# A change to a kernel

A Trainium2 kernel in Tile for eight cores. Each change is traced through the code before it is run; then its result is given, and at the end why.

## The inputs

From the reference program:

~~~python
D_MODEL = 1024
BATCH = 1
SEQ = 1024
DEPTH = 2
N_MIXERS = 2
N_LAYERS_A = (DEPTH + 1) // 2
N_LAYERS_B = DEPTH // 2
D_FF = 4 * D_MODEL
EPS = 1e-6
CHUNK = 128
A_WIDTH = 2 * D_MODEL
A_GROUPS = 8
A_GROUP_DIM = A_WIDTH // A_GROUPS
B_HEADS = 16
B_HEAD_DIM = D_MODEL // B_HEADS
Q_BLOCK = 128
kernel_name = "hybrid_gmlp_stickbreaking_trunk"
_drawn_inputs = setup_float32
def setup_float32(seed: int = 0) -> dict:
    key = jax.random.key(0)
    ks = jax.random.split(key, 16)
    f32 = jnp.float32
    def nrm(k, shape, scale):
        return jax.random.normal(k, shape, f32) * scale
    x = jax.random.normal(ks[0], (BATCH, SEQ, D_MODEL), f32)
    norm_mix_pre = 1.0 + nrm(ks[1], (DEPTH, D_MODEL), 0.02)
    norm_mix_post = 1.0 + nrm(ks[2], (DEPTH, D_MODEL), 0.02)
    norm_ffn_pre = 1.0 + nrm(ks[3], (DEPTH, D_MODEL), 0.02)
    norm_ffn_post = 1.0 + nrm(ks[4], (DEPTH, D_MODEL), 0.02)
    a_w_in = nrm(ks[5], (N_LAYERS_A, D_MODEL, 2 * A_WIDTH), D_MODEL ** -0.5)
    a_v_g = 1.0 + nrm(ks[6], (N_LAYERS_A, A_WIDTH), 0.02)
    a_v_b = nrm(ks[7], (N_LAYERS_A, A_WIDTH), 0.02)
    a_w_s = nrm(ks[8], (N_LAYERS_A, A_GROUPS, CHUNK, CHUNK), CHUNK ** -0.5)
    a_b_s = 1.0 + nrm(ks[9], (N_LAYERS_A, A_GROUPS, CHUNK), 0.01)
    a_w_out = nrm(ks[10], (N_LAYERS_A, A_WIDTH, D_MODEL), A_WIDTH ** -0.5)
    b_w_qkv = nrm(ks[11], (N_LAYERS_B, D_MODEL, 3 * D_MODEL), D_MODEL ** -0.5)
    b_w_out = nrm(ks[12], (N_LAYERS_B, D_MODEL, D_MODEL), D_MODEL ** -0.5)
    mlp_w1 = nrm(ks[13], (DEPTH, D_MODEL, D_FF), D_MODEL ** -0.5)
    mlp_w2 = nrm(ks[14], (DEPTH, D_FF, D_MODEL), D_FF ** -0.5)
    return {"x": x, "norm_mix_pre": norm_mix_pre, "norm_mix_post": norm_mix_post,
            "norm_ffn_pre": norm_ffn_pre, "norm_ffn_post": norm_ffn_post,
            "a_w_in": a_w_in, "a_v_g": a_v_g, "a_v_b": a_v_b, "a_w_s": a_w_s,
            "a_b_s": a_b_s, "a_w_out": a_w_out, "b_w_qkv": b_w_qkv, "b_w_out": b_w_out,
            "mlp_w1": mlp_w1, "mlp_w2": mlp_w2}
def setup_float32(seed=0):
    import zlib
    import numpy as np
    out = dict(_drawn_inputs(seed))
    spreads = {}
    factors = {'norm_mix_post': 2.898,
     'norm_ffn_pre': 3.342,
     'norm_ffn_post': 10.38,
     'a_v_g': 33.901,
     'a_v_b': 33.476,
     'a_b_s': 49.698}
    for name, (base, spread) in spreads.items():
        noise = np.random.default_rng([zlib.crc32(name.encode()), seed]).standard_normal(out[name].shape)
        drawn = base * np.exp(spread * noise) if base else spread * noise
        out[name] = __import__('jax').numpy.asarray(drawn.astype(out[name].dtype))
    for name, factor in factors.items():
        out[name] = (out[name] * factor).astype(out[name].dtype)
    return out
def setup_inputs():
    return {k: jnp.asarray(v).astype(jnp.bfloat16) for k, v in setup_float32(0).items()}
~~~

## The kernel

This version passes the check below.

~~~python
import contextlib
from concourse import bass, mybir
BF = mybir.dt.bfloat16
F32 = mybir.dt.float32
I32 = mybir.dt.int32
ACT = mybir.ActivationFunctionType
ALU = mybir.AluOpType
EPS = 1e-6
GROUP = [list(range(8))]
AXES = ("core_a", "core_b", "hbm")
NP = 4
PT = 256
OT = 32
def input_shard_spec():
    return {
        "a_v_g": (None, AXES),
        "a_v_b": (None, AXES),
        "a_w_s": (None, AXES, None, None),
        "a_b_s": (None, AXES, None),
        "a_w_out": (None, AXES, None),
        "mlp_w1": (None, None, AXES),
        "mlp_w2": (None, AXES, None),
        "b_w_out": (None, AXES, None),
    }
DELTA = {}
class Plan:
    def __init__(self, slots):
        self.tasks = []
        self.filler = None
        self.group = "start"
        self.slots = {k: [0.0] * n for k, n in slots.items()}
    def add(self, eng, dur, fn, deps=(), prio=5.0, acq=(), rel=(), lat=None, tab=None):
        name = fn.__qualname__ if fn is not None else "-"
        name = [n for n in name.split(".") if n not in ("<locals>", "fn", "_body")][-1]
        prio += DELTA.get(self.group, 0.0) + DELTA.get(self.group + "." + name, 0.0)
        t = dict(group=self.group, name=name, eng=eng, dur=dur, fn=fn, deps=[d for d in deps if d is not None], prio=prio, acq=acq, rel=rel,
                 lat=lat, tab=tab, id=len(self.tasks), end=None)
        self.tasks.append(t)
        return t
    def run(self):
        free, todo, order, table, sent = {}, list(self.tasks), [], None, ()
        while todo:
            best = None
            for t in todo:
                ok = True
                ready = 0.0
                for d in t["deps"]:
                    if d["end"] is None:
                        ok = False
                        break
                    lat = d["lat"] if d["lat"] is not None else (0.13 if d["eng"] == t["eng"] else 0.25)
                    ready = max(ready, d["end"] + (0.0 if d["eng"] == t["eng"] == "pe" else lat))
                if not ok:
                    continue
                for r in t["acq"]:
                    if not self.slots[r]:
                        ok = False
                        break
                    ready = max(ready, min(self.slots[r]) + 0.25)
                if not ok:
                    continue
                if t["eng"] == "dma" and t["deps"] and t["deps"][-1] is sent:
                    best = ((), max(ready, free.get("dma", 0.0)), t, "dma", t["dur"])
                    break
                if t["eng"] == "any":
                    sa, sd = max(ready, free.get("act", 0.0)), max(ready, free.get("dve", 0.0))
                    eng, dur = ("act", sc(t["dur"])) if sa + sc(t["dur"]) <= sd + ve(t["dur"]) else ("dve", ve(t["dur"]))
                else:
                    eng, dur = t["eng"], t["dur"] and t["dur"] + (1.3 if t["tab"] and t["tab"] != table else 0.0)
                est = max(ready, free.get(eng, 0.0))
                if dur is None:
                    dur = max(0.4, free.get("dma", 0.0) - est) + 0.35
                key = (int(est * 10 + 0.5), t["prio"], t["id"])
                if best is None or key < best[0]:
                    best = (key, est, t, eng, dur)
            _, est, t, eng, dur = best
            sent = t if t["dur"] is None else None
            if t["eng"] == "any":
                t["any"] = eng
            t["eng"], t["dur"] = eng, dur
            table = t["tab"] or table
            for r in t["acq"]:
                self.slots[r].remove(min(self.slots[r]))
            t["end"] = est + t["dur"]
            free[t["eng"]] = t["end"]
            for r in t["rel"]:
                self.slots[r].append(t["end"])
            todo.remove(t)
            order.append((est, t["id"], t))
        self.length = max(t["end"] for t in self.tasks)
        last = 2.5
        for t in sorted((t for t in self.tasks if t["eng"] == "pe"), key=lambda t: t["end"]):
            gap = t["end"] - t["dur"] - last
            if gap > 0.7 and t["group"] != "fin3":
                n = int(0.5 * (gap - 0.2) / 0.066)
                order.append((t["end"] - t["dur"] - 0.01, -1, dict(fn=lambda n=n: self.filler(n))))
            last = t["end"]
        for _, _, t in sorted(order, key=lambda o: (o[0], o[1])):
            if "any" in t:
                t["fn"](t["any"])
            elif t["fn"] is not None:
                t["fn"]()
def pe(cols):
    return cols / 1950.0 + 0.01
def sc(n):
    return 0.06 + n * 0.00083
def ve(n, rate=1.0):
    return 0.065 + n * 0.00104 * rate
def kernel(tc, ins, outs):
    nc = tc.nc
    out = outs[0]
    with contextlib.ExitStack() as es:
        es.enter_context(tc.manual_schedule())
        _body(tc, nc, ins, out, es)
def _body(tc, nc, ins, out, es):
    const = es.enter_context(tc.sbuf_pool(name="const", bufs=1))
    wp = es.enter_context(tc.sbuf_pool(name="wp", bufs=1))
    act = es.enter_context(tc.sbuf_pool(name="act", bufs=1))
    sm = es.enter_context(tc.sbuf_pool(name="sm", bufs=4))
    ps = es.enter_context(tc.psum_pool(name="ps", bufs=1))
    xin = []
    def load_x(c):
        t = act.tile([128, 1024], BF, name="xin", tag="xin", bufs=9)
        nc.sync.dma_start(out=t[:], in_=ins["x"][0, 128 * c:128 * c + 128, :])
        xin.append(t)
    load_x(0)
    load_x(1)
    pid = nc.partition_id()
    w_in = ins["a_w_in"][0].rearrange("(k p) n -> p k n", p=128)
    wv = wp.tile([128, 8, 256], BF, name="wv")
    nc.sync.dma_start(out=wv[:], in_=w_in[:, :, bass.ds(pid * 256 + 2048, 256)])
    gn = const.tile([64, 128], BF, name="gn")
    for n, key in enumerate(("norm_mix_pre", "norm_ffn_pre", "norm_mix_post", "norm_ffn_post")):
        nc.scalar.dma_start(out=gn[16 * n:16 * n + 16, :], in_=ins[key].rearrange("i (b p) -> (i b) p", p=128))
    load_x(2)
    load_x(3)
    for c in range(4, 8):
        load_x(c)
    wu = wp.tile([128, 8, 256], BF, name="wu")
    nc.sync.dma_start(out=wu[:], in_=w_in[:, :, bass.ds(pid * 256, 256)])
    xow = act.tile([128, 1024], BF, name="xow", tag="xin", bufs=9)
    for p in range(NP):
        nc.sync.dma_start(out=xow[OT * p:OT * p + OT, :], in_=ins["x"][0, bass.ds(pid * OT + PT * p, OT), :])
    wsn = const.tile([128, 128], BF, name="wsn")
    nc.sync.dma_start(out=wsn[:], in_=ins["a_w_s"][0, 0])
    vg = const.tile([128, 256], BF, name="vg")
    nc.sync.dma_start(out=vg[:], in_=ins["a_v_g"][0, :].partition_broadcast(128))
    r2l = const.tile([2, 256], BF, name="r2l")
    nc.vector.memset(r2l[:], 1.0)
    nc.sync.dma_start(out=r2l[0:1, :], in_=ins["a_v_b"][0:1, :])
    r2r = const.tile([2, 256], BF, name="r2r")
    for c in range(2):
        nc.sync.dma_start(out=r2r[1:2, 128 * c:128 * c + 128], in_=ins["a_b_s"][0, 0:1, :])
    woa = wp.tile([128, 2, 1024], BF, name="woa")
    nc.sync.dma_start(out=woa[:], in_=ins["a_w_out"][0].rearrange("(k p) n -> p k n", p=128))
    wf = [wp.tile([128, 8192], BF, name=f"wf{i}", tag=f"wf{i}", bufs=1) for i in range(2)]
    w1 = [w[:, 0:4096].rearrange("p (k n) -> p k n", k=8) for w in wf]
    w2 = [w[:, 4096:8192].rearrange("p (k n) -> p k n", k=4) for w in wf]
    wqkv = wp.tile([128, 8, 3, 128], BF, name="wqkv")
    wob = wp.tile([128, 1024], BF, name="wob")
    wq3 = ins["b_w_qkv"][0].rearrange("(k p) n -> p k n", p=128)
    def after(t, src):
        nc.vector.tensor_copy(out=t, in_=src)
    def load_part(dst, dram, src):
        after(dst[0:1, 0, 0:1], src)
        nc.sync.dma_start(out=dst, in_=dram)
    def load_w1(i, half, src):
        sl = slice(4 * half, 4 * half + 4)
        load_part(w1[i][:, sl, :], ins["mlp_w1"][i].rearrange("(k p) n -> p k n", p=128)[:, sl, :], src)
    def load_w2(i, half, src):
        sl = slice(2 * half, 2 * half + 2)
        load_part(w2[i][:, sl, :], ins["mlp_w2"][i].rearrange("(k p) n -> p k n", p=128)[:, sl, :], src)
    def load_qkv(n, src):
        load_part(wqkv[:, :, n, :], wq3[:, :, bass.ds(pid * 128 + 1024 * n, 128)], src)
    def load_wob(src):
        after(wob[0:1, 0:1], src)
        nc.sync.dma_start(out=wob[:], in_=ins["b_w_out"][0])
    ident = const.tile([128, 128], BF, name="ident")
    nc.gpsimd.memset(ident[:], 0.0)
    nc.gpsimd.affine_select(out=ident[:], in_=ident[:], compare_op=ALU.not_equal, fill=1.0, base=0,
                            pattern=[[-1, 128]], channel_multiplier=1)
    tri = const.tile([128, 128], BF, name="tri")
    nc.gpsimd.memset(tri[:], 1.0)
    nc.gpsimd.affine_select(out=tri[:], in_=tri[:], compare_op=ALU.is_ge, fill=0.0, base=0,
                            pattern=[[1, 128]], channel_multiplier=-1)
    negm = const.tile([128, 128], BF, name="negm")
    nc.gpsimd.memset(negm[:], 0.0)
    nc.gpsimd.affine_select(out=negm[:], in_=negm[:], compare_op=ALU.is_gt, fill=-30000.0, base=0,
                            pattern=[[-1, 128]], channel_multiplier=1)
    ones_c = const.tile([128, 1], BF, name="ones_c")
    nc.vector.memset(ones_c[:], 1.0)
    avg = const.tile([128, 1], BF, name="avg")
    nc.vector.memset(avg[:], 1.0 / 1024.0)
    avgs = const.tile([128, 128], BF, name="avgs")
    nc.vector.memset(avgs[:], 1.0 / 1024.0)
    mhalf = const.tile([128, OT], F32, name="mhalf")
    nc.vector.memset(mhalf[:], -0.5)
    ident_f = const.tile([128, 128], F32, name="ident_f")
    nc.vector.tensor_copy(out=ident_f[:], in_=ident[:])
    sel = const.tile([OT, 4, OT], F32, name="sel")
    nc.vector.tensor_copy(out=sel[:], in_=ident_f[0:OT, 0:OT].unsqueeze(1).broadcast_to([OT, 4, OT]))
    epst = const.tile([128, 1], F32, name="epst")
    nc.vector.memset(epst[:], EPS)
    wct = const.tile([128, 128], BF, name="wct")
    zeros = const.tile([128, 1024], BF, name="zeros")
    nc.gpsimd.memset(zeros[:], 0.0)
    gt = const.tile([128, 64], F32, name="gt")
    def gain(n, i, width):
        return gt[:, 16 * n + 8 * i:16 * n + 8 * i + 8].unsqueeze(2).broadcast_to([128, 8, width])
    def mm_tile(shape):
        return ps.tile(shape, F32, name="mm", tag="mm", bufs=3)
    def tr_tile(shape):
        return ps.tile(shape, BF, name="tr", tag="tr", bufs=2)
    def coll(p, dst, src, inc_kw, shared_in=False, part=0):
        with tc.collective(replica_groups=GROUP, shared_outs=[dst], shared_ins=[src] if shared_in else [],
                           sems=1, stream=("p", p, part)) as cc:
            inc = cc.remote_dma_broadcast_einops(dst, src, remote_sem=cc.sems[0], **inc_kw)
            cc.wait_inc(cc.sems[0], inc, acquire=[dst], acquire_for_writing=[src] if shared_in else [])
    misc = ps.tile([128, 512], F32, name="misc", tag="misc", bufs=1)
    turn = dict(st=0, po=0)
    def st_tile():
        turn["st"] = (turn["st"] + 1) % 4
        return misc[:, 256 + OT * turn["st"]:256 + OT * turn["st"] + OT]
    def po_tile():
        turn["po"] = 1 - turn["po"]
        return misc[:, 128 * turn["po"]:128 * turn["po"] + 128]
    plan = Plan(dict(mm=3, tr=2, pz=2, po=2, st=4, att=4, snd=3, hg=5, uT=4, gT=2, hid=2, rl=2, oT=2, h0=4, xs=2, vT=2, xr=2))
    add = plan.add
    def filler(n):
        for _ in range(n):
            nc.tensor.matmul(misc[:, 384:512], lhsT=ident[:], rhs=ident[:], start=True, stop=True)
    plan.filler = filler
    V = {}
    def load(us, fn, deps=()):
        return add("dma", us, fn, deps, lat=2.5)
    dx = [load(0.8, None) for _ in range(2)]
    dwv = load(1.7, None)
    dgn = load(0.2, None)
    dx += [load(0.8, None) for _ in range(6)]
    dwu = load(1.7, None)
    dxow = load(0.8, None)
    dsp = load(0.6, None)
    dwoa = load(1.7, None)
    h0 = [act.tile([128, 8, PT], BF, name="h0", tag="h0", bufs=4) for _ in range(NP)]
    def gains_fn():
        pg = tr_tile([128, 64])
        nc.tensor.transpose(pg[:], gn[:], ident[0:64, 0:64])
        nc.vector.tensor_copy(out=gt[:], in_=pg[:])
    tg = add("pe", 0.2, gains_fn, [dgn], prio=0, acq=["tr"], rel=["tr"], lat=0.5)
    th0 = []
    tv, tst = [], []
    def sq0(p, c):
        def fn():
            if c == 0:
                V["ss", p] = sm.tile([128, 2], F32, name="ss0", tag="ss0")
            junk = act.tile([128, 1024], BF, name="junk", bufs=2)
            nc.scalar.activation(out=junk[:], in_=xin[2 * p + c][:], func=ACT.Square, accum_out=V["ss", p][:, c:c + 1])
        return fn
    def pow0(p, c):
        def fn():
            t = sm.tile([128, 1], F32, name="t0", tag="t0")
            nc.gpsimd.tensor_scalar(out=t[:], in0=V["ss", p][:, c:c + 1], scalar1=1.0 / 1024, scalar2=EPS, op0=ALU.mult, op1=ALU.add)
            V["r0", p, c] = sm.tile([128, 1], F32, name="r0", tag="r0")
            nc.gpsimd.tensor_tensor(out=V["r0", p, c][:], in0=t[:], in1=mhalf[:, 0:1], op=ALU.pow)
        return fn
    def scale0(p, c):
        def fn():
            V["xs", p, c] = act.tile([128, 1024], BF, name="xs", bufs=2)
            nc.vector.tensor_scalar(out=V["xs", p, c][:], in0=xin[2 * p + c][:], scalar1=V["r0", p, c][:], scalar2=None, op0=ALU.mult)
        return fn
    def trans0(p, c):
        def fn():
            V["pt", p, c] = tr_tile([128, 8, 128])
            for k in range(8):
                nc.tensor.transpose(V["pt", p, c][:, k, :], V["xs", p, c][:, 128 * k:128 * k + 128], ident[:])
        return fn
    def evac0(p, c):
        def fn():
            for b in ((0, 4), (4, 8)) if p == 0 else ((0, 8),):
                nc.vector.tensor_tensor(out=h0[p][:, b[0]:b[1], 128 * c:128 * c + 128], in0=V["pt", p, c][:, b[0]:b[1], :],
                                        in1=gain(0, 0, 128)[:, b[0]:b[1], :], op=ALU.mult)
        return fn
    def vmm(p, c):
        def fn():
            pv = V["pv", p, c] = mm_tile([128, 256])
            for k in range(8):
                nc.tensor.matmul(pv[:], lhsT=h0[p][:, k, 128 * c:128 * c + 128], rhs=wv[:, k, :], start=(k == 0), stop=(k == 7))
        return fn
    def vgelu(p, c):
        def fn():
            V["vf", p, c] = act.tile([128, 256], F32, name="vf", tag="vf", bufs=8)
            nc.scalar.activation(out=V["vf", p, c][:], in_=V["pv", p, c][:], func=ACT.Gelu)
        return fn
    def vstat(p, c):
        def fn():
            if c == 0:
                V["st", p] = sm.tile([128, 2, 6], F32, name="bst", tag="bst")
            nc.vector.bn_stats(out=V["st", p][:, c, :], in_=V["vf", p, c][:])
        return fn
    def stat_coll(p):
        def fn():
            V["sr", p] = act.tile([128, 2, 8, 6], F32, name="sr", tag="sr", bufs=4)
            coll(p, V["sr", p][:], V["st", p][:], dict(repeat="R p c s -> S p c R s"))
        return fn
    def umm(p, b):
        def fn():
            if b == 0:
                V["pu", p] = mm_tile([128, 2, PT])
            for k in range(8):
                nc.tensor.matmul(V["pu", p][:, b, :], lhsT=wu[:, k, 128 * b:128 * b + 128], rhs=h0[p][:, k, :], start=(k == 0), stop=(k == 7))
        return fn
    def ugelu(p):
        def fn():
            V["uT", p] = act.tile([128, 2, PT], BF, name="uT", bufs=4)
            nc.scalar.activation(out=V["uT", p][:], in_=V["pu", p][:], func=ACT.Gelu)
        return fn
    tug = []
    for p in range(NP):
        plan.group = f"v{p}"
        s = [add("act", 0.95, sq0(p, 0), [dx[2 * p]], prio=1)]
        s.append(add("act", 0.95, sq0(p, 1), [dx[2 * p + 1], s[0]], prio=1))
        r = [add("pool", 0.7, pow0(p, c), [s[c]], prio=1) for c in range(2)]
        ev = []
        for c in range(2):
            t = add("dve", ve(1024, 0.26), scale0(p, c), [r[c]], prio=1, acq=["xs"])
            t = add("pe", 0.6, trans0(p, c), [t, tg], prio=1, acq=["tr"], rel=["xs"])
            t = add("dve", ve(1024), evac0(p, c), [t, tg], prio=1, rel=["tr"])
            ev.append(t)
        th0.append(ev)
        vs = []
        for c in range(2):
            t = add("pe", pe(2048), vmm(p, c), [ev[c], dwv], prio=2 + 0.1 * p, acq=["mm"])
            t = add("act", sc(256), vgelu(p, c), [t], prio=0.5, rel=["mm"], tab="gelu")
            vs.append(add("dve", ve(256), vstat(p, c), [t] + vs, prio=0.5))
        t = add("pool", None, stat_coll(p), vs, prio=1, lat=0.37)
        tst.append(add("dma", 0.2, None, [t], prio=0, lat=0.8))
        plan.group = f"u{p}"
        t1 = add("pe", pe(2048), umm(p, 0), ev + [dwu], prio=2.15 + 0.1 * p, acq=["mm"])
        t2 = add("pe", pe(2048), umm(p, 1), [t1], prio=2.15 + 0.1 * p)
        tug.append(add("act", sc(512), ugelu(p), [t2], prio=1, rel=["mm"], tab="gelu"))
    xT = [act.tile([128, 8, OT], F32, name=f"xT{p}") for p in range(NP)]
    def resid_pe():
        V["ptx"] = tr_tile([128, 8, 128])
        for k in range(8):
            nc.tensor.transpose(V["ptx"][:, k, :], xow[:, 128 * k:128 * k + 128], ident[:])
    def resid_cp():
        for p in range(NP):
            nc.vector.tensor_copy(out=xT[p][:], in_=V["ptx"][:, :, OT * p:OT * p + OT])
    plan.group = "resid"
    t = add("pe", 0.6, resid_pe, [dxow], prio=2.12, acq=["tr"])
    tres = add("dve", 1.4, resid_cp, [t], prio=2.12, rel=["tr"])
    def sp_trans():
        V["pw"] = tr_tile([128, 128])
        nc.tensor.transpose(V["pw"][:], wsn[:], ident[:])
    def sp_mask():
        nc.vector.tensor_tensor(out=wct[:], in0=V["pw"][:], in1=tri[:], op=ALU.mult)
    def sp_sum():
        V["prs"] = ps.tile([128, 128], F32, name="prs", tag="pz", bufs=2)
        nc.tensor.matmul(V["prs"][0:1, :], lhsT=ones_c[:], rhs=wct[:], start=True, stop=True)
    def sp_row():
        nc.vector.tensor_copy(out=r2r[0:1, :].rearrange("o (c t) -> o c t", c=2), in_=V["prs"][0:1, :].unsqueeze(1).broadcast_to([1, 2, 128]))
    t = add("pe", 0.12, sp_trans, [dsp], prio=2.06, acq=["tr"])
    t = add("dve", 0.2, sp_mask, [t], prio=1.5, rel=["tr"])
    t = add("pe", 0.12, sp_sum, [t], prio=2.0, acq=["pz"])
    tsp = add("dve", 0.33, sp_row, [t], prio=1.5, rel=["pz"])
    dw = {}
    def V_m(key, p):
        return lambda: V["m", key, p][0:1, 0, 0:1]
    sr00 = lambda p: V["sr", p][0:1, 0, 0, 0:1]
    dw["w1", 0] = [load(1.6, lambda h=h: load_w1(0, h, sr00(h)), [tst[h]]) for h in range(2)]
    dw["w2", 0] = [load(1.6, lambda h=h: load_w2(0, h, sr00(2 + h)), [tst[2 + h]]) for h in range(2)]
    def project(p, key, nk, lhs, rhs, deps, prio, cut=False):
        def pmm(j):
            def fn():
                pm = V["pm", p, j] = mm_tile([128, 2, PT])
                for b in range(2):
                    for k in range(nk):
                        nc.tensor.matmul(pm[:, b, :], lhsT=lhs(k, 2 * j + b), rhs=rhs(k), start=(k == 0), stop=(k == nk - 1))
            return fn
        def evac(j):
            def fn(eng):
                if ("snd", key, p) not in V:
                    V["snd", p] = V["snd", key, p] = act.tile([128, 8, 8, OT], BF, name="snd", tag="snd", bufs=3)
                src = V["pm", p, j][:].rearrange("p b (s t) -> p s b t", s=8)
                cp = nc.scalar.copy if eng == "act" else nc.vector.tensor_copy
                cp(out=V["snd", p][:, :, 2 * j:2 * j + 2, :], in_=src)
            return fn
        def red(b0, b1):
            def fn():
                if b0 == 0:
                    V["m", key, p] = act.tile([128, 8, OT], BF, name="rs", tag="rs", bufs=4)
                coll(p, V["m", key, p][:, b0:b1].rearrange("p b t -> p (b t)"), V["snd", p][:, :, b0:b1].rearrange("p s b t -> p s (b t)"),
                     dict(reduce="R p S f -> S p f", op=ALU.add), shared_in=True, part=b0)
            return fn
        plan.group = f"proj{key}{p}"
        ev, first, arr = [], [], []
        for j in range(4):
            t = add("pe", pe(2 * nk * PT), pmm(j), deps + first, prio=prio, acq=["mm", "snd"] if j == 0 else ["mm"])
            first = first or [t]
            ev.append(add("any", 512, evac(j), [t], prio=prio - 0.5,
                          rel=["mm"]))
            if j == 3 or (cut and j == 1):
                t = add("pool", None, red(0 if j == 1 or not cut else 4, 2 * j + 2), ev[0:2] if j == 1 else ev[2:4] if cut else ev, prio=0, lat=0.37)
                arr.append(add("dma", 1.46 if cut else 2.91, None, [t], prio=0, rel=["snd"] if j == 3 else [], lat=0.75))
        return arr[-1], ev[-1]
    def bc(r):
        return r.unsqueeze(1).broadcast_to([128, 8, OT])
    def mean_sq(p, src, dep, prio, wide=False):
        def sqf():
            V["sq", p] = sm.tile([128, 8, OT], BF, name="sq", tag="sq")
            nc.scalar.activation(out=V["sq", p][:], in_=src()[:], func=ACT.Square)
        def ones():
            pq = V["pq", p] = st_tile()
            for b in range(8):
                nc.tensor.matmul(pq[0:OT, 0:1], lhsT=V["sq", p][:, b, :], rhs=avg[:], start=(b == 0), stop=(b == 7))
        def ones_wide():
            pq = V["pq", p] = st_tile()
            for b in range(8):
                nc.tensor.matmul(pq, lhsT=avgs[:], rhs=V["sq", p][:, b, :], start=(b == 0), stop=(b == 7))
        t = add("act", sc(256) + 0.03, sqf, [dep], prio=prio)
        return add("pe", 0.29, ones_wide if wide else ones, [t], prio=prio, acq=["st"])
    def rsqrt(p, src, dep, scaled=None):
        def eps():
            V["t", p] = sm.tile([128, 1], F32, name="tp", tag="tp")
            bias = V[scaled, "eps"] if scaled else epst
            nc.scalar.activation(out=V["t", p][0:OT, :], in_=V["pq", p][0:OT, 0:1], func=ACT.Identity, bias=bias[0:OT, 0:1])
        def power():
            V["rp", p] = sm.tile([128, 1], F32, name="rp", tag="rp")
            nc.gpsimd.tensor_tensor(out=V["rp", p][0:OT, :], in0=V["t", p][0:OT, :], in1=mhalf[0:OT, 0:1], op=ALU.pow)
        t = mean_sq(p, src, dep, 0)
        t = add("act", 0.15, eps, [t, V[scaled, "task"] if scaled else None], prio=0, rel=["st"])
        return add("pool", 0.55, power, [t], prio=0)
    def rms(p, src, dep, scaled=None):
        def spread():
            pr = st_tile()
            nc.tensor.matmul(pr, lhsT=V["rp", p][0:OT, :].broadcast_to([OT, 128]), rhs=ident_f[0:OT, 0:OT], start=True, stop=True)
            V["r", p] = pr
        t = rsqrt(p, src, dep, scaled)
        return add("pe", 0.28, spread, [t], prio=0, acq=["st"])
    def root(p, src, dep, scaled=None):
        def eps_add():
            V["te", p] = sm.tile([128, OT], F32, name="te", tag="te")
            nc.vector.tensor_tensor(out=V["te", p][:], in0=V["pq", p], in1=V[scaled, "eps"][:], op=ALU.add)
        def sqrt():
            V["t", p] = sm.tile([128, OT], F32, name="rr", tag="rr")
            if scaled:
                nc.scalar.activation(out=V["t", p][:], in_=V["te", p][:], func=ACT.Sqrt)
            else:
                nc.scalar.activation(out=V["t", p][:], in_=V["pq", p], func=ACT.Sqrt, bias=epst[:])
        def recip():
            V["r", p] = sm.tile([128, OT], F32, name="ri", tag="ri")
            nc.vector.reciprocal(out=V["r", p][:], in_=V["t", p][:])
        t = mean_sq(p, src, dep, 0, wide=True)
        if scaled:
            t = add("dve", 0.12, eps_add, [t, V[scaled, "task"]], prio=0, rel=["st"])
        t = add("act", 0.2, sqrt, [t], prio=0, rel=[] if scaled else ["st"], tab="sqrt")
        return add("dve", 0.13, recip, [t], prio=0)
    def post(p, key, n, i, arr, scaled=None):
        def gm():
            V["t1", p] = sm.tile([128, 8, OT], F32, name="t1", tag="t1")
            nc.vector.tensor_tensor(out=V["t1", p][:], in0=V["m", key, p][:], in1=gain(n, i, OT), op=ALU.mult)
        def nm():
            V["t2", p] = sm.tile([128, 8, OT], F32, name="t2", tag="t2")
            nc.vector.tensor_tensor(out=V["t2", p][:], in0=V["t1", p][:], in1=bc(V["r", p]), op=ALU.mult)
        def upd():
            nc.vector.tensor_tensor(out=xT[p][:], in0=xT[p][:], in1=V["t2", p][:], op=ALU.add)
        plan.group = f"post{n}{i}{p}"
        r = (rms if i else root)(p, lambda: V["m", key, p], arr, scaled)
        t1 = add("dve", ve(256), gm, [arr], prio=0.1)
        t = add("dve", ve(256), nm, [t1, r], prio=0, rel=["st"] if i else [])
        return add("dve", ve(256), upd, [t, tres], prio=0)
    def gather(p, key, t):
        def fn():
            hg = V["hg", key, p] = act.tile([128, 8, 8, OT], BF, name="hg", tag="hg", bufs=5)
            coll(p, hg[:].rearrange("p r b t -> p r (b t)"), V["h", p][:].rearrange("p b t -> p (b t)"), dict(repeat="R p f -> S p R f"))
        t = add("pool", None, fn, [t], prio=0, acq=["hg"], lat=0.37)
        return add("dma", 1.46, None, [t], prio=0, lat=0.75)
    def pre(p, i, dep):
        def gx():
            V["t3", p] = sm.tile([128, 8, OT], F32, name="t3", tag="t1")
            nc.vector.tensor_tensor(out=V["t3", p][:], in0=xT[p][:], in1=gain(0, i, OT), op=ALU.mult)
        def nx():
            V["h", p] = sm.tile([128, 8, OT], BF, name="hs", tag="hs")
            nc.vector.tensor_tensor(out=V["h", p][:], in0=V["t3", p][:], in1=bc(V["r", p]), op=ALU.mult)
        plan.group = f"pre{p}"
        r = rms(p, lambda: xT[p], dep)
        t1 = add("dve", ve(256), gx, [dep], prio=0.1)
        t = add("dve", ve(256), nx, [t1, r], prio=0, rel=["st"])
        return gather(p, "m", t)
    def pre_ffn(p, i, dep):
        key = ("f", i, p)
        def gx():
            V["h", p] = sm.tile([128, 8, OT], BF, name="hs", tag="hs")
            nc.vector.tensor_tensor(out=V["h", p][:], in0=xT[p][:], in1=gain(1, i, OT), op=ALU.mult)
        m, n = (OT, 1) if i else (128, OT)
        def factor():
            t = sm.tile([128, OT], F32, name="fe", tag="fe")
            nc.vector.tensor_scalar(out=t[0:m, 0:n], in0=V["pq", p][0:m, 0:n], scalar1=EPS, scalar2=None, op0=ALU.add)
            V[key, "eps"] = sm.tile([128, OT], F32, name="fr", tag="fr", bufs=6)
            nc.vector.scalar_tensor_tensor(out=V[key, "eps"][0:m, 0:n], in0=t[0:m, 0:n], scalar=EPS, in1=t[0:m, 0:n],
                                           op0=ALU.mult, op1=ALU.mult)
        plan.group = f"preffn{i}{p}"
        t = add("dve", ve(256), gx, [dep], prio=0)
        t = gather(p, ("f", i), t)
        r = mean_sq(p, lambda: xT[p], dep, 0.2, wide=i == 0)
        V[key, "task"] = add("dve", 0.3, factor, [r], prio=0.2, rel=["st"])
        V["x", p] = dep
        return t
    mv = sm.tile([128, 8, 2], F32, name="mv", bufs=1)
    tv = sm.tile([128, 8], F32, name="tv", bufs=1)
    rv = sm.tile([128, 8], F32, name="rv", bufs=1)
    def aggr(p):
        def fn():
            for c in range(2):
                nc.vector.bn_aggr(out=mv[:, 2 * p + c, :], in_=V["sr", p][:, c].rearrange("p r s -> p (r s)"))
            nc.vector.tensor_scalar(out=tv[:, 2 * p:2 * p + 2], in0=mv[:, 2 * p:2 * p + 2, 1], scalar1=EPS, scalar2=None, op0=ALU.add)
        return fn
    def rvpow(p):
        def fn():
            nc.gpsimd.tensor_tensor(out=rv[:, 2 * p:2 * p + 2], in0=tv[:, 2 * p:2 * p + 2], in1=mhalf[:, 0:2], op=ALU.pow)
        return fn
    def vnorm(p, c):
        def fn():
            i = 2 * p + c
            V["wcs", i] = sm.tile([128, 128], BF, name="wcs", tag="wcs")
            nc.vector.tensor_scalar(out=V["wcs", i][:], in0=wct[:], scalar1=rv[:, i:i + 1], scalar2=None, op0=ALU.mult)
            V["vn", i] = sm.tile([128, 256], BF, name="vn", tag="vn")
            nc.vector.scalar_tensor_tensor(out=V["vn", i][:], in0=V["vf", p, c][:], scalar=mv[:, i, 0:1], in1=vg[:], op0=ALU.subtract, op1=ALU.mult)
        return fn
    def mix(p):
        def fn():
            pm = V["mix", p] = mm_tile([128, 2, PT])
            for b in range(2):
                nc.tensor.matmul(pm[:, b, :], lhsT=r2l[:, 128 * b:128 * b + 128], rhs=r2r[:], start=True, stop=False)
                for c in range(2):
                    nc.tensor.matmul(pm[:, b, 128 * c:128 * c + 128], lhsT=V["vn", 2 * p + c][:, 128 * b:128 * b + 128],
                                     rhs=V["wcs", 2 * p + c][:], start=False, stop=c == 1)
        return fn
    def gate(p):
        def fn():
            V["gT", p] = act.tile([128, 2, PT], BF, name="gT", bufs=2)
            nc.vector.tensor_tensor(out=V["gT", p][:], in0=V["mix", p][:], in1=V["uT", p][:], op=ALU.mult)
        return fn
    thg = {}
    for p in range(NP):
        plan.group = f"mix{p}"
        t = add("dve", 0.4, aggr(p), [tst[p]], prio=0.9 + 0.1 * p)
        t = add("pool", 0.7, rvpow(p), [t], prio=0)
        vn = [add("dve", 0.6, vnorm(p, c), [t, tsp], prio=0.9 + 0.1 * p) for c in range(2)]
        t = add("pe", 0.75, mix(p), vn + [tug[p]], prio=1.5 + 0.1 * p, acq=["mm"])
        t = add("dve", ve(512), gate(p), [t, tug[p]], prio=0.9 + 0.1 * p, rel=["mm"])
        arr, _ = project(p, "a", 2, lambda k, b: woa[:, k, 128 * b:128 * b + 128], lambda k, p=p: V["gT", p][:, k, :], [t, dwoa], 1.5 + 0.1 * p)
        ma = V_m("a", p)
        if p < 3:
            dw["qkv"] = dw.get("qkv", []) + [load(0.8, lambda n=p, ma=ma: load_qkv(n, ma()), [arr])]
        else:
            dw["wob"] = [load(0.8, lambda ma=ma: load_wob(ma()), [arr])]
        t = post(p, "a", 2, 0, arr)
        thg[p] = pre_ffn(p, 0, t)
    def ffn(p, i, tin, prio):
        def hmm(j, b):
            def fn():
                hg = V["hg", ("f", i), p]
                if b == 0:
                    V["ph", p, j] = mm_tile([128, 2, PT])
                f = 128 * (2 * j + b)
                for k in range(8):
                    nc.tensor.matmul(V["ph", p, j][:, b, :], lhsT=w1[i][:, k, f:f + 128], rhs=hg[:, :, k, :], start=(k == 0), stop=(k == 7))
            return fn
        def relu(j):
            def fn():
                V["rl", p, j] = act.tile([128, 2, PT], BF, name="rl", bufs=2)
                nc.scalar.activation(out=V["rl", p, j][:], in_=V["ph", p, j][:], func=ACT.Relu)
            return fn
        def sqr(j):
            def fn():
                if ("hid", i, p) not in V:
                    V["hid", p] = V["hid", i, p] = act.tile([128, 4, PT], BF, name="hid", bufs=2)
                rl = V["rl", p, j]
                nc.vector.tensor_tensor(out=V["hid", p][:, 2 * j:2 * j + 2, :], in0=rl[:], in1=rl[:], op=ALU.mult)
            return fn
        plan.group = f"ffn{i}{p}"
        sq, first = [], []
        for j in range(2):
            t = add("pe", pe(2048), hmm(j, 0), [tin] + first + dw["w1", i], prio=prio, acq=["mm", "hid"] if j == 0 else ["mm"])
            first = [t]
            t = add("pe", pe(2048), hmm(j, 1), [t], prio=prio, rel=["hg"] if j == 1 else [])
            t = add("act", sc(512), relu(j), [t], prio=prio, acq=["rl"], rel=["mm"])
            sq.append(add("dve", ve(512, 0.52), sqr(j), [t], prio=prio, rel=["rl"]))
        arr, _ = project(p, ("f", i), 4, lambda k, b: w2[i][:, k, 128 * b:128 * b + 128], lambda k: V["hid", p][:, k, :],
                         sq + dw["w2", i], prio, cut=p == 3 and i == 1)
        plan.tasks[arr["id"]]["rel"] = arr["rel"] + ["hid"]
        return arr
    for p in range(NP):
        arr = ffn(p, 0, thg[p], 3 + 0.1 * p)
        mf = V_m(("f", 0), p)
        fn, key = (load_w1, "w1") if p < 2 else (load_w2, "w2")
        dw[key, 1] = dw.get((key, 1), []) + [load(1.6, lambda fn=fn, h=p % 2, mf=mf: fn(1, h, mf()), [arr])]
        t = post(p, ("f", 0), 3, 0, arr, scaled=("f", 0, p))
        thg[p] = pre(p, 1, t)
    kT = act.tile([128, 1024], BF, name="kT")
    vN = act.tile([128, 8, 128], BF, name="vN")
    qT = act.tile([128, 2, 1024], BF, name="qT")
    nc.gpsimd.memset(qT[64:128, 0], 0.0)
    nc.gpsimd.memset(qT[0:64, 1], 0.0)
    def qkv(p, tin):
        def qkmm(n):
            def fn():
                if n == 0:
                    V["qk", p] = mm_tile([128, 2, PT])
                for k in range(8):
                    nc.tensor.matmul(V["qk", p][:, n, :], lhsT=wqkv[:, k, n, :], rhs=V["hg", "m", p][:, :, k, :], start=(k == 0), stop=(k == 7))
            return fn
        def qcp(h):
            def fn(eng):
                hp = slice(64 * h, 64 * h + 64)
                (nc.scalar.copy if eng == "act" else nc.vector.tensor_copy)(out=qT[hp, h, PT * p:PT * p + PT], in_=V["qk", p][hp, 0, :])
            return fn
        def kcp(eng):
            (nc.scalar.copy if eng == "act" else nc.vector.tensor_copy)(out=kT[:, PT * p:PT * p + PT], in_=V["qk", p][:, 1, :])
        def vmm():
            V["vv", p] = mm_tile([128, PT])
            for k in range(8):
                nc.tensor.matmul(V["vv", p][:], lhsT=wqkv[:, k, 2, :], rhs=V["hg", "m", p][:, :, k, :], start=(k == 0), stop=(k == 7))
        def vcp(eng):
            V["vT", p] = act.tile([128, PT], BF, name="vT", bufs=2)
            (nc.scalar.copy if eng == "act" else nc.vector.tensor_copy)(out=V["vT", p][:], in_=V["vv", p][:])
        def vtr():
            V["ptv", p] = tr_tile([128, 2, 128])
            for c in range(2):
                nc.tensor.transpose(V["ptv", p][:, c, :], V["vT", p][:, 128 * c:128 * c + 128], ident[:])
        def vtc(eng):
            (nc.scalar.copy if eng == "act" else nc.vector.tensor_copy)(out=vN[:, 2 * p:2 * p + 2, :], in_=V["ptv", p][:])
        plan.group = f"qkv{p}"
        pr = 1.0 + 0.1 * p
        t = add("pe", pe(2048), qkmm(0), [tin] + dw["qkv"], prio=pr, acq=["mm"])
        t = add("pe", pe(2048), qkmm(1), [t], prio=pr)
        q = add("any", 256, qcp(0), [t], prio=pr)
        q = add("any", 256, qcp(1), [t, q], prio=pr)
        k = add("any", 256, kcp, [t, q], prio=pr, rel=["mm"])
        t = add("pe", pe(2048), vmm, [tin] + dw["qkv"], prio=pr + 0.01, acq=["mm"], rel=["hg"])
        t = add("any", 256, vcp, [t], prio=pr, acq=["vT"], rel=["mm"])
        t = add("pe", 0.15, vtr, [t], prio=pr, acq=["tr"], rel=["vT"])
        return [q, k], add("any", 256, vtc, [t], prio=pr, rel=["tr"])
    def attend(c, h, qk, pr):
        L = 128 * (c + 1)
        hp = slice(64 * h, 64 * h + 64)
        def scores(n0, n1):
            def fn():
                last = n1 == L
                if n0 == 0:
                    V["kp", c, h] = act.tile([128, 1024], F32, name="kp", tag="h0", bufs=4)
                    V["be", c, h] = act.tile([128, 1024], BF, name="be", tag="xin", bufs=9)
                pz = V["pz", c, h, n0] = ps.tile([128, 512], F32, name="pz", tag="pz", bufs=2)
                nc.tensor.matmul(pz[:, 0:n1 - n0], lhsT=qT[:, h, 128 * c:128 * c + 128], rhs=kT[:, n0:n1], start=True, stop=not last)
                if last:
                    nc.tensor.matmul(pz[:, L - 128 - n0:L - n0], lhsT=ident[:], rhs=negm[:], start=False, stop=True)
            return fn
        def sig(n0, n1):
            def fn():
                pz = V["pz", c, h, n0]
                nc.scalar.activation(out=V["kp", c, h][:, n0:n1], in_=pz[:, 0:n1 - n0], func=ACT.Sigmoid, scale=-0.125)
            return fn
        def sigb(n0, n1):
            def fn():
                nc.scalar.activation(out=V["be", c, h][:, n0:n1], in_=V["pz", c, h, n0][:, 0:n1 - n0], func=ACT.Sigmoid, scale=0.125)
            return fn
        def scan(n0, n1):
            def fn():
                if n1 == L:
                    V["P", c, h] = act.tile([128, 1028], BF, name="P", bufs=3)
                    nc.vector.memset(V["P", c, h][:, L:L + 1], 1.0)
                P, kp = V["P", c, h], V["kp", c, h]
                nc.vector.tensor_tensor_scan(out=P[:, n0:n1][:, ::-1], data0=kp[:, n0:n1][:, ::-1], data1=zeros[:, 0:n1 - n0],
                                             initial=1.0 if n1 == L else P[:, n1:n1 + 1], op0=ALU.mult, op1=ALU.add)
            return fn
        def amul():
            A = V["A", c, h] = act.tile([128, 1024], BF, name="A", tag="xin", bufs=9)
            nc.vector.tensor_tensor(out=A[:, 0:L], in0=V["be", c, h][:, 0:L], in1=V["P", c, h][:, 1:L + 1], op=ALU.mult)
        def atr():
            pt = V["pta", c, h] = tr_tile([128, 8, 128])
            for s in range(c + 1):
                nc.tensor.transpose(pt[:, s, :], V["A", c, h][:, 128 * s:128 * s + 128], ident[:])
        def acp(eng):
            AT = V["AT", c, h] = act.tile([128, 8, 128], BF, name="AT", tag="xin", bufs=9)
            (nc.scalar.copy if eng == "act" else nc.vector.tensor_copy)(out=AT[:, 0:c + 1, :], in_=V["pta", c, h][:, 0:c + 1, :])
        plan.group = f"att{c}"
        sg, sb, first = [], [], None
        for n0 in range(0, L, 512):
            n1 = min(n0 + 512, L)
            t = add("pe", pe(n1 - n0 + (128 if n1 == L else 0)), scores(n0, n1), qk + [first, chain[-1]], prio=pr,
                    acq=(["pz", "att", "po"] if h == 0 else ["pz", "att"]) if n0 == 0 else ["pz"])
            first = first or t
            if n0 == 0:
                chain.append(t)
            sg.append(add("act", sc(n1 - n0), sig(n0, n1), [t], prio=pr, tab="sig"))
            sb.append(add("act", sc(n1 - n0), sigb(n0, n1), [t, sg[-1]], prio=pr, rel=["pz"], tab="sig"))
        t = None
        for n0 in reversed(range(0, L, 512)):
            n1 = min(n0 + 512, L)
            t = add("dve", ve(n1 - n0, 2.0), scan(n0, n1), [sg[n0 // 512], t], prio=pr)
        t = add("dve", ve(L, 0.52), amul, [t] + sb, prio=pr - 0.5)
        t = add("pe", 0.07 * (c + 1), atr, [t], prio=pr - 0.5, acq=["tr"])
        t = add("any", L, acp, [t], prio=pr - 0.5, rel=["tr"])
        return t
    def av(c):
        def fn():
            po = V["po", c] = po_tile()
            for s in range(c + 1):
                for h in range(2):
                    hp = slice(64 * h, 64 * h + 64)
                    nc.tensor.matmul(po[hp, :], lhsT=vN[:, s, hp], rhs=V["AT", c, h][:, s, :], start=(s == 0), stop=(s == c))
        return fn
    def ocopy(p, c):
        def fn(eng):
            if c % 2 == 0:
                V["oT", p] = act.tile([128, PT], BF, name="oT", bufs=2)
            (nc.scalar.copy if eng == "act" else nc.vector.tensor_copy)(out=V["oT", p][:, 128 * (c % 2):128 * (c % 2) + 128], in_=V["po", c])
        return fn
    qks, tvs, chain = [], [], [None]
    for p in range(NP):
        a, b = qkv(p, thg[p])
        qks += a
        tvs.append(b)
        oc = []
        pr = 1.05 + 0.1 * p
        for c in (2 * p, 2 * p + 1):
            t = [attend(c, h, list(qks), pr + 0.01 * h) for h in range(2)]
            plan.group = f"att{c}"
            t = add("pe", 0.13 + 0.066 * (c + 1), av(c), t + tvs, prio=pr - 0.5, rel=["att", "att"])
            oc.append(add("any", 128, ocopy(p, c), [t] + oc, prio=0.5, rel=["po"], acq=["oT"] if c % 2 == 0 else []))
        arr, ev = project(p, "b", 1, lambda k, b: wob[:, 128 * b:128 * b + 128], lambda k, p=p: V["oT", p][:], oc + dw["wob"], 0.6)
        plan.tasks[ev["id"]]["rel"] = ev["rel"] + ["oT"]
        t = post(p, "b", 2, 1, arr)
        thg[p] = pre_ffn(p, 1, t)
    def finish(p, arr):
        def order():
            V["xr", p] = sm.tile([128, 2, 2, 128], BF, name="xr", tag="xr", bufs=2)
            x = xT[p][:].rearrange("p (q j) t -> p q j t", j=2)
            hi, lo = (V["xr", p][:, n].rearrange("p j (q t) -> p q j t", t=OT) for n in range(2))
            nc.gpsimd.tensor_copy(out=hi, in_=x)
            nc.gpsimd.tensor_tensor(out=lo, in0=x, in1=hi, op=ALU.subtract)
        def rtr():
            V["pf", p] = ps.tile([128, 2, 2, 128], F32, name="pf", tag="pz", bufs=2)
            for j in range(2):
                for n in range(2):
                    nc.tensor.matmul(V["pf", p][:, 0, j, :], lhsT=V["xr", p][:, n, j], rhs=ident[:], start=(n == 0), stop=(n == 1))
        def gm():
            V["g", p] = sm.tile([128, 2, 128], BF, name="hs", tag="hs")
            nc.vector.tensor_tensor(out=V["g", p][:].rearrange("p j (q t) -> p q j t", t=OT),
                                    in0=V["m", ("f", 1), p][:].rearrange("p (q j) t -> p q j t", j=2),
                                    in1=gain(3, 1, OT).rearrange("p (q j) t -> p q j t", j=2), op=ALU.mult)
        def gmt():
            for j in range(2):
                nc.tensor.matmul(V["pf", p][:, 1, j, :], lhsT=V["g", p][:, j], rhs=ident[:],
                                 start=True, stop=True)
        def res():
            V["fr", p] = sm.tile([128, 256], F32, name="frs", tag="frs")
            nc.scalar.copy(out=V["fr", p][:].rearrange("p (j f) -> p j f", j=2), in_=V["pf", p][:, 0])
        def spread4():
            V["r", p] = st_tile()
            nc.tensor.matmul(V["r", p][:, 0:1], lhsT=sel[:].rearrange("k q t -> k (q t)"), rhs=V["rp", p][0:OT, :], start=True, stop=True)
        cut = ((0, 1), (1, 2)) if p == 3 else ((0, 2),)
        def upd(j):
            def fn():
                if j[0] == 0:
                    V["fo", p] = act.tile([128, 2, 128], BF, name="fo", bufs=2)
                sl = slice(*j)
                nc.vector.scalar_tensor_tensor(out=V["fo", p][:, sl], in0=V["pf", p][:, 1, sl], scalar=V["r", p][:, 0:1],
                                               in1=V["fr", p][:].rearrange("p (j f) -> p j f", j=2)[:, sl], op0=ALU.mult, op1=ALU.add)
            return fn
        def gather(j):
            def fn():
                sl = slice(*j)
                if "xg" not in V:
                    V["xg"] = wp.tile([128, 8, 1024], BF, name="xg", tag="wf0", bufs=1)
                xg = V["xg", p, j] = V["xg"][:, 2 * p + j[0]:2 * p + j[1]].rearrange("p j (r f) -> p (j r f)", f=128).rearrange(
                    "p (r j f) -> p r j f", r=8, f=128)
                coll(p, xg.rearrange("p r j f -> p r (j f)"), V["fo", p][:, sl].rearrange("p j f -> p (j f)"), dict(repeat="R p f -> S p R f"), part=j[0])
            return fn
        def store(j):
            def fn():
                o = out[0, PT * p:PT * p + PT, :].rearrange("(r t) (q j f) -> q t r j f", t=OT, q=4, j=2)
                for q in range(4):
                    (nc.scalar if p == 3 and q % 2 else nc.sync).dma_start(out=o[q, :, :, j[0]:j[1]], in_=V["xg", p, j][OT * q:OT * q + OT])
            return fn
        plan.group = f"fin{p}"
        tr = add("pool", 1.0, order, [V["x", p]], prio=4 + 0.1 * p, acq=["xr"])
        tr = add("pe", 0.3, rtr, [tr], prio=4 + 0.1 * p, acq=["pz"])
        tr = add("act", sc(256), res, [tr], prio=1, rel=["xr"])
        t1 = add("dve", ve(256), gm, [arr], prio=0.1)
        t1 = add("pe", 0.16, gmt, [t1, tr], prio=0)
        r = rsqrt(p, lambda: V["m", ("f", 1), p], arr, ("f", 1, p))
        r = add("pe", 0.1, spread4, [r], prio=0, acq=["st"])
        t = r
        for j in cut:
            w = (j[1] - j[0]) / 2
            t = add("dve", ve(256 * w), upd(j), [t1, r, t], prio=0, rel=["pz", "st"] if j[1] == 2 else [])
            g = add("pool", None, gather(j), [t], prio=0, lat=0.37)
            g = add("dma", 1.46 * w, None, [g], prio=0, lat=0.75)
            add("dma", 1.6 * w, store(j), [g], prio=0, lat=2.0)
    for p in range(NP):
        finish(p, ffn(p, 1, thg[p], 3 + 0.1 * p))
    plan.run()
    print("planned", plan.length)
~~~

## The check

Each version is built for the chip and then run in the instruction-level simulator with its race detector on. The run must end, and the outputs must be finite and agree with the reference within bounds. A version can fail by a data race, a semaphore race, a deadlock, NaN or inf, wrong values, a read of memory that it has not written, or a refusal by the build. The simulator fills memory that was never written with NaN and refuses most reads of bytes that still belong to an earlier tile. Tile gives a tile its slot at its first write; tiles of one tag take their slots in the order in which the code first writes them, while other ready work may be reordered; a deadlock over slots is found when the kernel is built.

## Change 1, to the kernel above

~~~diff
--- before.py
+++ after.py
@@ -22,7 +22,17 @@
         "mlp_w2": (None, AXES, None),
         "b_w_out": (None, AXES, None),
     }
-DELTA = {}
+DELTA = {
+    "att0.sig": 0.5, "att2": 3.8, "att3": 8.15, "att3.amul": 1.85, "att4.scan": 1.92, "att5": -12.98, "att6": -1.42,
+    "att7": -1.73, "ffn13": -6.13, "fin0": 2.21, "fin1": -2.22, "fin1.spread4": -3.61, "fin2": 4.19,
+    "fin2.ones": -1.98, "mix2": -0.44, "mix3.mix": -1.43, "post200": 8.71, "post211": -9.86, "post212.gm": 0.15,
+    "post303": 0.62, "post303.eps_add": -7.04, "pre3": 5.06, "pre3.gx": -1.45, "preffn01": 5.67, "preffn03": 14.32,
+    "preffn10": 6.39, "preffn10.gx": -3.77, "preffn11.gx": -0.35, "preffn11.ones": 1.23, "proj('f', 0)0.pmm": 0.22,
+    "proj('f', 0)1": 13.26, "proj('f', 1)0": -2.27, "proj('f', 1)2.pmm": -3.79, "proja3": 8.71, "projb1": -20.44,
+    "projb2": -1.66, "projb2.pmm": 1.53, "projb3": -1.28, "qkv0": 9.51, "qkv1": 14.2, "qkv1.kcp": 2.53, "qkv2": 3.25,
+    "qkv3": 4.19, "resid.sp_sum": 1.4, "u0.umm": -0.06, "u2": 29.57, "u3": 8.93, "v1": 3.83, "v2": 6.18, "v3": 0.77,
+    "v3.scale0": 13.42,
+}
 class Plan:
     def __init__(self, slots):
         self.tasks = []
@@ -663,7 +673,8 @@
             return fn
         def sigb(n0, n1):
             def fn():
-                nc.scalar.activation(out=V["be", c, h][:, n0:n1], in_=V["pz", c, h, n0][:, 0:n1 - n0], func=ACT.Sigmoid, scale=0.125)
+                nc.gpsimd.tensor_scalar(out=V["be", c, h][:, n0:n1], in0=V["kp", c, h][:, n0:n1], scalar1=-1.0, scalar2=1.0,
+                                        op0=ALU.mult, op1=ALU.add)
             return fn
         def scan(n0, n1):
             def fn():
@@ -693,8 +704,8 @@
             first = first or t
             if n0 == 0:
                 chain.append(t)
-            sg.append(add("act", sc(n1 - n0), sig(n0, n1), [t], prio=pr, tab="sig"))
-            sb.append(add("act", sc(n1 - n0), sigb(n0, n1), [t, sg[-1]], prio=pr, rel=["pz"], tab="sig"))
+            sg.append(add("act", sc(n1 - n0), sig(n0, n1), [t], prio=pr, rel=["pz"], tab="sig"))
+            sb.append(add("pool", 0.07 + (n1 - n0) / 1400, sigb(n0, n1), [sg[-1]], prio=pr))
         t = None
         for n0 in reversed(range(0, L, 512)):
             n1 = min(n0 + 512, L)
~~~

### Trace

1. The diff has three hunks.
 - `DELTA` goes from empty to about 45 priority offsets. These are read only in `Plan.add`, and alter the emission order of tasks that share rotating regions (`misc`), slot counts and tags `P`, `h0`, `xin`, `pz`, `rs`.
 - `sigb` stops being an ACT Sigmoid on PSUM `pz`. It becomes a GPSIMD `tensor_scalar` from `kp` (F32, tag `h0`, bufs 4) to `be` (BF, tag `xin`, bufs 9).
 - In `attend`, `rel=["pz"]` moves from the `sigb` task to the `sig` task. The `sigb` task moves to engine `pool` and depends on `sg[-1]` alone.

2. Operand legality of the new op. The Trainium skill (PSUM page) states that GpSimd cannot reach PSUM. `V["kp", c, h]` and `V["be", c, h]` both come from `act`, an SBUF pool, so neither operand is in PSUM. Scalars are the immediates -1.0 and 1.0. F32 in and BF16 out is an ordinary elementwise cast, and `pow0` already issues `nc.gpsimd.tensor_scalar` with two immediate operations. Legal.

3. Value of the new op. Is `be` the same function? Before, it was sigmoid(z/8). Now it is 1 - sigmoid(-z/8), which is equal. Masked entries have z near -30000, so the argument of `sig` is near +3750, `kp` is 1 and `be` is 0, as wanted. For small `be` the subtraction from a fp32 `kp` loses absolute precision near 1e-7, plus the table's small error, and the bf16 result then multiplies `P`. That is far below bf16 noise on the significant weights. No infinity is formed.

4. Who writes the bytes of `kp` that `sigb` reads? `sig(n0, n1)` writes `kp[:, n0:n1]`, and `sigb` reads the same range. For c=0: 0:128. For c=4: 0:512, then 512:640. For c=7: 0:512 and 512:1024. The dependency `[sg[-1]]` is the `sig` just appended for the same n0, so emission puts the writer first and Tile adds the ACT-to-Pool semaphore. Every column of `be[:, 0:L]` read by `amul` is written, since `amul` depends on all of `sb`.

5. Is `pz` released too soon? After the change its only reader is `sig`. The third matmul to need a slot is emitted after a `sig` releases one, and Tile's own release waits for that read. Nothing else reads `V["pz", c, h, n0]`. Closed.

6. Lifetime of `kp`. Readers are `scan` on DVE and `sigb` on Pool. A head's `att` slot is returned by `av`, behind `acp`, `atr` and `amul`, and `amul` waits for both the last scan and all of `sb`. So at most 4 `kp` tiles live against 4 `h0` buffers, provided the four `h0` activations have gone. `h0[p]` dies at the last of its `vmm` and `umm` reads. Could "u2": 29.57 or "u3": 8.93 push those past attention? `qkv0` needs `dw["qkv"]`, which needs the arrivals of mixes 0 to 2, which need `tug[2]`; so u0 to u2 precede every score. For u3 the plan keys on `int(est * 10 + 0.5)` before priority, so an idle PE slot during the collectives takes it. Three buffers are free in any case.

7. Lifetime of `be`, now first written by Pool. Per head, `be` lives until `amul`, `A` until `atr`, `AT` until `av`. At an instant one head holds two only at the hand-over, so four heads hold about 5 to 8 of 9 buffers. `xin` and `xow` were read long before.

8. `P` has bufs=3 and no plan slot, while `att=4`. Can a fourth `P` be first written before any `amul`? That would leave a DVE scan waiting on a later DVE `amul`, a slot deadlock. For an ordinary head, `amul` has priority pr-0.5 and beats the next scan when ready. `sigb` on Pool costs 0.07+512/1400 = 0.44 us after `sig`, while the scan of 512 costs 1.13 us, so `sb` is normally finished when the scan ends. "att3": 8.15 with "att3.amul": 1.85 gives `amul` 10.65 against scan 9.30, so both att3 heads may hold `P`. att4 scans stand at 3.17 and its `amul` at 0.75, so att4 head 0 would release before head 1 scans. A fourth live `P` therefore needs Pool held by a collective just then (duration `max(0.4, dma backlog) + 0.35`). Possible on paper, not shown; this remains the main doubt.

9. Plan deadlock: does any acquire cycle appear by reordering? `pmm(0)` takes `mm` and `snd` together; `evac` returns `mm`. `hid` holders wait on `mm`, `rl` and `snd`, and the holders of `snd` end at the arrival. `rtr` may hold both `pz` early, but finishing p needs `ffn(p, 1)`, which uses no `pz`, and its weights come from layer-0 arrivals. `att` and `po` are acquired through `chain` in order. No cycle.

10. Round-robin regions. `st_tile` rotates over four columns by emission, while slots count only totals. A delayed reader, such as `factor` of preffn03 (14.5) or preffn10 (6.59), would be overwritten only if four further `st_tile` calls were emitted before it. Since time precedes priority, that needs a DVE queue full for that long. `po_tile` needs a similar delay of `ocopy(3)` across all of chunk 5. Not shown.

11. Name reuse under reorder. `V["sq", p]`, `V["pq", p]` in preffn and the later post are separated by gather, two matmul layers and a reduction. In the layer-0 FFN post, `xT[p]` is updated only after `eps_add`, which depends on the `factor` task. PSUM groups are emitted whole inside one function, so a start flag in `misc` cannot fall within `av`.

12. Pool neighbours. The Trainium skill (GPSIMD page) warns that consecutive Pool instructions do not order cores against each other. `sigb` reads what ACT wrote and stays on its own partitions, and the collectives' sources come from other engines, so no such pair appears. Port sharing with DVE affects time only.

13. Weighing. The riskiest new access is the Pool read of `kp` and write of `be`; `[sg[-1]]` and `[t] + sb` into `amul` close it. The residual risk is a slot deadlock on `P`, then a stale `misc` column; both depend on a particular planned order that the printed lines do not produce. The forecast is a pass.

Verdict before the run: it passes the check (chance of passing: 70 in 100).

### Result

The version deadlocked.

~~~text
concourse.bass_interp.DeadlockException: Deadlock detected!
Tile P_1840 (needed by I-1841, InstMemset from kernel.py::683) is waiting for a slot of tag 'P' (without tag= or offset=, a tile's tag is its name) of pool 'act' (bufs=3); all of that tag's slots are held by P_1782, P_1797, P_1811.
If the tiles on a line above must be live at the same time, raise bufs= for their tag or give some of them another tag.
Core 0, ins I-1842, InstTensorScalarPtr from kernel.py::685 deadlocked waiting for instruction I-1841, InstMemset from kernel.py::683 to start in instruction I-1842
Core 0, ins I-1844, InstTensorTensor from kernel.py::690 deadlocked waiting for instruction I-1842, InstTensorScalarPtr from kernel.py::685 to start in instruction I-1844
Core 0, ins I-1855, InstTensorScalarPtr from kernel.py::685 deadlocked waiting for instruction I-1842, InstTensorScalarPtr from kernel.py::685 to complete in instruction I-1855
Core 0, ins I-1855, InstTensorScalarPtr from kernel.py::685 deadlocked waiting for instruction I-1844, InstTensorTensor from kernel.py::690 to start in instruction I-1855
Core 0, ins I-1857, InstMatmult from kernel.py::694 deadlocked waiting for instruction I-1844, InstTensorTensor from kernel.py::690 to complete in instruction I-1857
Core 0, ins I-1858, InstMatmult from kernel.py::694 deadlocked waiting for instruction I-1844, InstTensorTensor from kernel.py::690 to complete in instruction I-1858
Core 0, ins I-1858, InstMatmult from kernel.py::694 deadlocked waiting for instruction I-1857, InstMatmult from kernel.py::694 to start in instruction I-1858
Core 0, ins I-1859, InstMatmult from kernel.py::694 deadlocked waiting for instruction I-1858, InstMatmult from kernel.py::694 to start in instruction I-1859
Core 0, ins I-1859, InstMatmult from kernel.py::694 
~~~

## Trying a fix

Step 8 found this: P_1840's memset I-1841 blocks DVE with all three `P` slots held; I-1844, behind it, is likely the first head's `amul` needed to free one. `att=4` permits four heads before `av`, so the tag needs four buffers, whatever order `DELTA` plans.

~~~diff
--- before.py
+++ after.py
@@ -680,5 +680,5 @@
             def fn():
                 if n1 == L:
-                    V["P", c, h] = act.tile([128, 1028], BF, name="P", bufs=3)
+                    V["P", c, h] = act.tile([128, 1028], BF, name="P", bufs=4)
                     nc.vector.memset(V["P", c, h][:, L:L + 1], 1.0)
                 P, kp = V["P", c, h], V["kp", c, h]
~~~

A head returns `att` in `av`, after its `amul` has read `P`, so at most four `P` tiles lack an emitted release, and four buffers suffice. The planned order stays as it was. The extra buffer takes 2056 bytes plus padding; the printed tiles then total roughly 204 KiB per partition, below the usable 208 KiB. What remains is a second fault hidden behind the deadlock, such as a `misc` column reused early under the new priorities. Chance of passing: 83 in 100.

The patched version passed the check.

The run confirms that a fourth `P` buffer clears the deadlock; the patched version was not run on a chip. It cures the fault, keeps change 1 and costs 2056 bytes plus padding per partition. "the tag needs four buffers, whatever order" is too strong: four are enough under any planned order, but three passed under the earlier one. "first head's" is a guess, since no head is printed. `vn` and `wcs`, four buffers each, also lack a plan counter; no run shows them failing.

## Why change 1 failed

Where the last reads stand behind a later first write on its queue, or wait for it through another, a tag's buffers must cover the tiles that the emitted order keeps open, since a tile takes its slot at its first write and gives it back only after its last reader. Under `tc.manual_schedule`, when the last reader of every held tile of the tag stands behind the waiting write on one queue, no slot ever comes free. For `P` both are on DVE: the memset before the first scan, and `amul`.

The plan has no counter for `P`, so only the printed `bufs=3` limited it, while `att=4` lets four heads be open. Before change 1 nothing but the planned order protected these lines. Both parts of the change move that order: `DELTA` alters priorities, and `sigb` on Pool changes when `sb` is ready. The runs do not separate their shares.

On a chip. The build stops while the instructions are being ordered, so no program exists and nothing reaches a chip.

The trace in hindsight. Step 8 reached the right mechanism but dismissed it: "Possible on paper, not shown". It assumed that a fourth live `P` needs "Pool held by a collective", and compared the att4 scans with no `amul` but att4's own.

Its own numbers said more. `att3.amul` stands at 10.65, the att4 scans at 3.17 and 3.18, so within one time bucket both att4 scans outrank the `amul` of both att3 heads. Two att3 tiles and two att4 tiles make four, which `att=4` allows. It also left out att5: 1.25 - 12.98 gives scans near -11.73, ahead of att4's `amul` at 0.75. Which heads collided in the run is not printed.

A finished `sb` makes `amul` ready but does not place it before another ready scan. Nor does a lower priority number: `amul` is ready 0.13 after its own last scan, so a scan of another head that is already ready can fall in an earlier time bucket and go first. The step's "att4 head 0 would release before head 1 scans" therefore does not follow.

Step 9 looked for cycles only among counted slots, so `P` fell outside it. Step 13's "the printed lines do not produce" was asserted without running the plan. The patched version passed, so the check showed no second fault behind this one. Step 1's "about 45" offsets is a miscount: `DELTA` has 51 entries.

To carry over. When a change alters priorities or moves work to another engine in a planned kernel, compare each tag's `bufs` with the tiles that may be open at once. If the plan does not count that tag, check every later first write against the earlier tiles' last reads, whether they stand behind it on the same queue or wait for it through another.
